# A change to a kernel

A Trainium2 kernel in Tile. Each change is traced through the code before it is run; then its result is given, and at the end why.

## The inputs

From the reference program:

~~~python
D_MODEL = 1024
BATCH = 1
SEQ = 256
DEPTH = 2
EPS = 1e-6
NEG_INF = -1e30
HEAD_DIM = 64
ATT_HEADS = 8
ATT_WIDTH = ATT_HEADS * HEAD_DIM
MOBA_BLOCK = 256
MOBA_TOPK = 3
MOBA_Q_CHUNK = 32
ROPE_THETA = 10000.0
CONV_WIDTH = 256
CONV_GROUPS = 4
CONV_KERNEL = 31
GLA_HEADS = 4
GLA_DK = 64
GLA_DV = 64
GLA_KWIDTH = GLA_HEADS * GLA_DK
GLA_VWIDTH = GLA_HEADS * GLA_DV
GLA_GATE_RANK = 16
GLA_TAU = 16.0
GLA_CHUNK = 64
MIX_WIDTH = ATT_WIDTH + CONV_WIDTH + GLA_VWIDTH
IN_WIDTH = 3 * ATT_WIDTH + 2 * CONV_WIDTH + 2 * GLA_KWIDTH + 2 * GLA_VWIDTH + GLA_GATE_RANK
D_FF = 2816
FFN_RES = 0.5
N_MOD = 9
CHUNK = 64
N_MEM = 256
Q_BLOCK = 128
NORM_EPS = 1e-6
NEG_INF_2 = -1e30
A_HEADS = 4
A_DK = 128
A_DV = 128
A_QK = A_HEADS * A_DK
A_V = A_HEADS * A_DV
SHORT_CONV = 4
B_WIDTH = 512
B_BLOCKS = 8
B_BLOCK_DIM = B_WIDTH // B_BLOCKS
B_CONV = 4
LRU_C = 8.0
C_HEADS = 4
C_DK = 64
C_DV = 2 * C_DK
D_HEADS = 4
Q_LORA = 256
KV_LORA = 128
D_NOPE = 64
D_ROPE = 32
D_DV = 128
X_HEADS = 4
def setup_inputs(seed=0):
    out = dict(first_inputs(seed))
    for name, value in second_inputs(seed + 1).items():
        if name != "x":
            out[name + "_2"] = value
    return out
def setup_inputs(seed=0):
    import zlib
    import numpy as np
    out = dict(_drawn_inputs(seed))
    spreads = {}
    factors = {'ffn1_norm': 4.182,
     'mix_norm': 3.017,
     'q_norm': 8.0,
     'k_norm': 8.0,
     'conv_b': 7.437,
     'conv_norm_g': 5.67,
     'conv_norm_b': 8.0,
     'gla_gate_b': 7.625,
     'gla_out_norm': 7.562,
     'ffn2_norm': 4.762,
     'norm_mix_2': 5.161,
     'norm_x_2': 8.0,
     'norm_mem_2': 8.0,
     'x_q_norm_2': 8.0,
     'x_k_norm_2': 8.0,
     'norm_ffn_2': 5.277,
     'ev_o_norm_2': 8.0,
     'ev_conv_b_b_2': 2.903,
     'ev_gate_a_b_2': 8.0,
     'ev_gate_x_b_2': 8.0,
     'od_c_q_norm_2': 8.0,
     'od_c_k_norm_2': 8.0,
     'od_lam_q1_2': 64.0,
     'od_lam_k1_2': 64.0,
     'od_c_sub_norm_2': 64.0,
     'od_q_lat_norm_2': 8.0,
     'od_kv_lat_norm_2': 8.0,
     'od_d_q_norm_2': 21.365,
     'od_d_k_norm_2': 8.0,
     'od_lam_q2_2': 3.559,
     'od_lam_k2_2': 3.521}
    for name, (base, spread) in spreads.items():
        noise = np.random.default_rng([zlib.crc32(name.encode()), seed]).standard_normal(out[name].shape)
        drawn = base * np.exp(spread * noise) if base else spread * noise
        out[name] = __import__('jax').numpy.asarray(drawn.astype(out[name].dtype))
    for name, factor in factors.items():
        out[name] = (out[name] * factor).astype(out[name].dtype)
    return out
~~~

## The kernel

This version passes the check below. Parts that the changes do not touch are left out, as marked.

~~~python
import math
from contextlib import ExitStack, contextmanager
import numpy as np
import concourse.bass as bass
import concourse.tile as tile
from concourse import mybir
F32 = mybir.dt.float32
F32R = mybir.dt.float32r
BF16 = mybir.dt.bfloat16
I32 = mybir.dt.int32
AF = mybir.ActivationFunctionType
ALU = mybir.AluOpType
AX = mybir.AxisListType
PSUM = bass.MemoryType.PSUM
P = 128
S = 256
D = 1024
NK = D // P
FF = 2816
NF = FF // P
PIECE = 8
PPT = 2
EPS = 1e-6
NEG = -1e30
SET_LN_EXP = 6
N_TILES = 275
GRAIN = 3
BANKS = {"pj": 4, "sc": 2, "ms": 2}
def _ceil(a, b):
    return -(-a // b)
def _fm(a):
    return a.reshape(-1, P).T
def _two(a):
    return np.tile(a, 2).reshape(P, 1)
def _rows(a):
    return np.tile(a.reshape(1, -1), (P, 1))
def _taps(a):
    t, c = a.shape
    return a.T.reshape(c // P, P, t).transpose(1, 0, 2).reshape(P, -1)
def _col96(a):
    out = np.zeros((P, 1), a.dtype)
    out[:96, 0] = a
    return out
COLS = (
    [(f"{n}{l}", n, l, _fm, 8) for l in range(2) for n in ("ffn1_norm", "mix_norm", "ffn2_norm")]
    + [(f"ada_b{l}", "ada_b", l, _fm, 72) for l in range(2)]
    + [(f"{n}{l}", n, l, _two, 1) for l in range(2) for n in ("q_norm", "k_norm", "gla_out_norm")]
    + [(f"conv_w{l}", "conv_w", l, _taps, 62) for l in range(2)]
    + [(f"{n}{l}", n, l, _fm, 2) for l in range(2) for n in ("conv_b", "conv_norm_g", "conv_norm_b", "gla_gate_b")]
    + [(f"{n}{l}", n + "_2", l, _fm, 8) for l in range(2) for n in ("norm_mix", "norm_x", "norm_mem", "norm_ffn")]
    + [(f"{n}{l}", n + "_2", l, _fm, 1) for l in range(2) for n in ("x_q_norm", "x_k_norm")]
    + [("ev_conv_qkv", "ev_conv_qkv_2", 0, _taps, 48), ("ev_conv_b_w", "ev_conv_b_w_2", 0, _taps, 16)]
    + [(n, n + "_2", 0, _fm, 4) for n in ("ev_conv_b_b", "ev_gate_a_b", "ev_gate_x_b", "ev_lru_l")]
    + [("ev_o_norm", "ev_o_norm_2", 0, _fm, 1)]
    + [(n, n + "_2", 0, _rows, 4) for n in ("ev_a_log", "ev_dt_bias")]
    + [(n, n + "_2", 0, _two, 1) for n in ("od_c_q_norm", "od_c_k_norm")]
    + [(n, n + "_2", 0, _rows, 64) for n in ("od_lam_q1", "od_lam_k1", "od_lam_q2", "od_lam_k2")]
    + [("od_c_sub_norm", "od_c_sub_norm_2", 0, _fm, 1), ("od_q_lat_norm", "od_q_lat_norm_2", 0, _fm, 2)]
    + [("od_kv_lat_norm", "od_kv_lat_norm_2", 0, _fm, 1)]
    + [(n, n + "_2", 0, _col96, 1) for n in ("od_d_q_norm", "od_d_k_norm")]
)
COL_AT = {}
_at = 0
for _c in COLS:
    COL_AT[_c[0]] = (_at, _c[4])
    _at += _c[4]
N_COLS = _at
def _constants():
    i = np.arange(P)
    same = (i[:, None] // 64) == (i[None, :] // 64)
    half = np.zeros((P, P), np.float32)
    for m in range(P):
        if m % 64 < 32:
            half[m + 32, m] = -1.0
        else:
            half[m - 32, m] = 1.0
    quarter = np.zeros((P, P), np.float32)
    for m in range(64, 96):
        if m % 32 < 16:
            quarter[m + 16, m] = -1.0
        else:
            quarter[m - 16, m] = 1.0
    f32 = np.float32
    scan = np.ones((P, S), f32)
    scan[:, ::64] = 0.0
    inv = f32(1.0) / np.power(f32(10000.0), np.arange(0, 64, 2, dtype=f32) / f32(64))
    inv2 = np.power(f32(10000.0), -(np.arange(16, dtype=f32) / f32(16)))
    parts = {
        "ident": np.eye(P),
        "b64": same / 64.0,
        "half": half,
        "quarter": quarter,
        "upto": same & (i[:, None] <= i[None, :]),
        "same": same,
        "cneg": -1.0 * (i[:, None] % 64 < np.arange(64)[None, :]),
        "cid": 1.0 * (i[:, None] % 64 == np.arange(64)[None, :]),
        "causal": np.where(i[None, :] <= i[:, None], 0.0, NEG),
        "chunked": np.where(i[None, :] // 64 <= i[:, None] // 64, 0.0, NEG),
        "upto_neg": np.where(same & (i[:, None] <= i[None, :]), 0.0, NEG),
        "scan": scan,
        "inv": inv[i % 32].reshape(P, 1),
        "inv2": inv2[i % 16].reshape(P, 1),
    }
    at, out = {}, []
    n = 0
    for k, v in parts.items():
        at[k] = (n, v.shape[1])
        n += v.shape[1]
        out.append(v.astype(np.float32))
    return np.ascontiguousarray(np.concatenate(out, 1)), at
CONSTS, CONST_AT = _constants()
def _pack_block(inp, desc, out):
    if desc is None:
        return
    name, layer, row, pieces = desc
    w = inp[name][layer]
    for to, frm, width in pieces:
        out[:, to : to + width] = w[row : row + P, frm : frm + width]
class Thread:
    def __init__(self, gen):
        self.gen, self.done, self.value = gen, False, None
    def step(self):
        try:
            next(self.gen)
        except StopIteration as e:
            self.done, self.value = True, e.value
        return self.done
class Kernel:
    def __init__(self, ctx, tc, aps):
        self.tc, self.nc, self.ctx, self.aps = tc, tc.nc, ctx, aps
        self.uid = 0
        self.order = []
        self.nblk = self.npiece = 0
        self.ready = []
        pool = lambda name, bufs, **kw: ctx.enter_context(tc.tile_pool(name=name, bufs=bufs, **kw))
        self.cp = pool("const", 1)
        self.xp = pool("x", 1)
        self.xs = pool("xs", 1)
        self.rawp = pool("raw", 3)
        self.wp = pool("w", 6)
        self.pps = pool("pps", 8, space=PSUM)
        self.ph = None
        self.live = dict.fromkeys(BANKS, 0)
    def t(self, pool, shape, dtype, tag, bufs=None):
        self.uid += 1
        kw = {} if bufs is None else {"bufs": bufs}
        return pool.tile(shape, dtype, tag=tag, name=f"{tag}_{self.uid}", **kw)
    def w(self, tag, shape=(P, S), dtype=F32, bufs=None):
        if bufs is None:
            bufs = 2
            if tuple(shape) == (P, S) and dtype == F32:
                tag, bufs = "s", self.shorts
        return self.t(self.ph, list(shape), dtype, tag, bufs)
    def bank(self, tag="ms"):
        self.live[tag] += 1
        return self.t(self.pps, [P, 512], F32, tag, BANKS[tag])
    def free(self, n=1, tag="pj"):
        self.live[tag] -= n
    def room(self, n=1, tag="pj"):
        for _ in range(200):
            if self.live[tag] + n <= BANKS[tag]:
                break
            yield
    @contextmanager
    def phase(self, name, shorts=14):
        old = self.ph
        self.live = dict.fromkeys(BANKS, 0)
        self.shorts = shorts
        with self.tc.tile_pool(name=name, bufs=1, reuse_waits="tile") as p:
            self.ph = p
            yield
        self.ph = old
    def col(self, name, i=0, n=None):
        at, width = COL_AT[name]
        return self.cols[:, at + i : at + (width if n is None else i + n)]
    def const(self, name):
        at, n = CONST_AT[name]
        return self.cst[:, at : at + n]
    def tables(self, which=SET_LN_EXP):
        nc = self.nc
        load = mybir.InstLoadActFuncSet(name=nc.get_next_instruction_name(), act_func_set_id=which, ins=[], outs=[])
        self.tc.keep_in_program_order(nc.scalar.add_instruction(load))
    def setup(self):
        nc, cp = self.nc, self.cp
        self.cols = self.t(cp, [P, N_COLS], F32, "cols")
        nc.sync.dma_start(self.cols, self.aps["cols"])
        self.cst = self.t(cp, [P, CONSTS.shape[1]], F32, "cst")
        nc.sync.dma_start(self.cst, self.aps["consts"])
        self.eps = self.t(cp, [P, 1], F32, "eps")
        nc.vector.memset(self.eps, EPS)
        self.ones = self.t(cp, [P, P], F32, "ones")
        nc.vector.memset(self.ones, 1.0)
        self.cneg, self.cid = self.const("cneg"), self.const("cid")
        self.bf = {}
        for n in ("ident", "causal", "chunked", "upto_neg"):
            b = self.t(cp, [P, P], BF16, "bf_" + n)
            nc.vector.tensor_copy(b, self.const(n))
            self.bf[n] = b
    def load_fm(self, name, pool, tag, bufs=None):
        out = []
        for k in range(NK):
            x = self.t(pool, [P, S], F32, f"{tag}{k}", bufs)
            self.nc.sync.dma_start(x, self.aps[name][k * P : (k + 1) * P])
            out.append(x)
        return out
    def _piece(self):
        nc = self.nc
        q = self.npiece % PPT
        if q == 0:
            assert self.npiece // PPT < N_TILES
            self.raw = self.t(self.rawp, [P, PPT, PIECE * P], F32, "raw")
            nc.sync.dma_start(self.raw, self.aps["wstream"][self.npiece // PPT].rearrange("p (a b) -> p a b", a=PPT))
        wh = self.t(self.wp, [P, PIECE * P], F32R, "wh")
        wl = self.t(self.wp, [P, PIECE * P], F32R, "wl")
        src = self.raw[:, q, :]
        nc.scalar.activation(wh, src, AF.Copy)
        nc.vector.tensor_tensor(wl, src, wh, op=ALU.subtract)
        self.npiece += 1
        self.ready.append((wh, wl))
    def block(self, name, layer, row, col, n=1):
        if self.nblk % PIECE + n > PIECE:
            pad = PIECE - self.nblk % PIECE
            self.order += [None] * pad
            self.nblk += pad
        i = self.nblk
        while self.npiece * PIECE < min(i + n + 2 * PIECE, N_TILES * PPT * PIECE):
            self._piece()
        for j in range(n):
            self.order.append((name, layer, row, ((0, col + j * P, P),) if isinstance(col, int) else col))
        self.nblk += n
        wh, wl = self.ready[i // PIECE]
        o = (i % PIECE) * P
        return wh[:, o : o + n * P], wl[:, o : o + n * P]
    def mm(self, out, lhsT, rhs, start=True, stop=True):
        self.nc.tensor.matmul(out, lhsT, rhs, start=start, stop=stop, skip_group_check=True)
    def mm3(self, out, a, b, start, stop):
        self.mm(out, a[0], b[0], start, False)
        self.mm(out, a[0], b[1], False, False) if a[0].shape[1] == P else self.mm(out, a[1], b[0], False, False)
        self.mm(out, a[1], b[0], False, stop) if a[0].shape[1] == P else self.mm(out, a[0], b[1], False, stop)
    def split(self, src, tag, bufs=2, pool=None):
        hi = self.t(pool or self.ph, [P, S], F32R, tag + "h", bufs)
        lo = self.t(pool or self.ph, [P, S], F32R, tag + "l", bufs)
        self.nc.scalar.activation(hi, src, AF.Copy)
        self.nc.vector.tensor_tensor(lo, src, hi, op=ALU.subtract)
        return hi, lo
    def split_h(self, src, k):
        hi = self.t(self.xs, [P, S], F32R, f"xh{k}")
        lo = self.t(self.xs, [P, S], F32R, f"xl{k}")
        self.nc.scalar.activation(hi, src, AF.Copy)
        self.nc.vector.tensor_tensor(lo, src, hi, op=ALU.subtract)
        return hi, lo
    def weave(self, main):
        self.threads = []
        m = Thread(main)
        while not m.done or self.threads:
            if not m.done:
                m.step()
            for t in list(self.threads):
                if t.step():
                    self.threads.remove(t)
        return m.value
    def start(self, gen):
        t = Thread(gen)
        self.threads.append(t)
        return t
    def join(self, *threads):
        while not all(t.done for t in threads):
            yield
    def g_proj(self, h, name, layer, col, nk=NK, tag="pj"):
        if tag == "pj":
            yield from self.room()
        ps = self.bank(tag)[:, :S]
        for k in range(nk):
            self.mm3(ps, self.block(name, layer, k * P, col), h[k], k == 0, k == nk - 1)
            if k % GRAIN == GRAIN - 1:
                yield
        return ps
    def proj(self, *args, **kw):
        g = self.g_proj(*args, **kw)
        while True:
            try:
                next(g)
            except StopIteration as e:
                return e.value
    def g_proj_tok(self, h, name, layer, col, n, nk=NK):
        yield from self.room(2)
        ps = [self.bank("pj")[:, : n * P] for _ in range(2)]
        for k in range(nk):
            wh, wl = self.block(name, layer, k * P, col, n)
            for t in range(2):
                xh, xl = (a[:, t * P : (t + 1) * P] for a in h[k])
                self.mm(ps[t], xh, wh, k == 0, False)
                self.mm(ps[t], xh, wl, False, False)
                self.mm(ps[t], xl, wh, False, k == nk - 1)
                if n == 4 or t:
                    yield
        return ps
    def token_norm(self, x, gain, shift=None):
        nc = self.nc
        acc = None
        ps = self.bank()[:, :S]
        for k in range(NK):
            sq = self.w("sq")
            nc.scalar.activation(sq, x[k], AF.Square)
            if 0 < k < NK - 2:
                s = self.w("sqa")
                nc.vector.tensor_tensor(s, acc, sq, op=ALU.add)
                sq = s
            acc = sq
            if k >= NK - 3:
                self.mm(ps, self.ones, acc, k == NK - 3, k == NK - 1)
        r = self.w("rs")
        nc.scalar.activation(r, ps, AF.Ln, bias=self.eps, scale=1.0 / D)
        nc.scalar.activation(r, r, AF.Exp, scale=-0.5)
        out = []
        for k in range(NK):
            u = self.w("u")
            nc.vector.scalar_tensor_tensor(u, x[k], gain[:, k : k + 1], r, op0=ALU.mult, op1=ALU.mult)
            hi = self.t(self.xs, [P, S], F32R, f"xh{k}")
            lo = self.t(self.xs, [P, S], F32R, f"xl{k}")
            if shift is None:
                nc.scalar.activation(hi, u, AF.Copy)
                nc.vector.tensor_tensor(lo, u, hi, op=ALU.subtract)
            else:
                nc.scalar.activation(hi, u, AF.Identity, bias=shift[:, k : k + 1])
                nc.vector.scalar_tensor_tensor(lo, u, shift[:, k : k + 1], hi.bitcast(F32), op0=ALU.add, op1=ALU.subtract)
            out.append((hi, lo))
        return out
    def g_rstd(self, srcs, ones, scale, parts=slice(0, P)):
        nc = self.nc
        sqs = []
        for src, rows in srcs:
            sq = self.w("rsq")
            nc.scalar.activation(sq[rows], src, AF.Square)
            sqs.append(sq)
        yield
        ss = self.bank()[:, :S]
        for n, sq in enumerate(sqs):
            self.mm(ss[parts], ones, sq[parts], n == 0, n == len(sqs) - 1)
        yield
# ... lines 341 to 345 left out
    def g_rms(self, ps, ones, scale, gain, parts=slice(0, P), free=0):
        r = yield from self.g_rstd([(ps, parts)], ones, scale, parts)
        out = self.w("rms")
        self.nc.vector.scalar_tensor_tensor(out[parts], ps, gain, r[parts], op0=ALU.mult, op1=ALU.mult)
        self.free(free)
        return out
    def residual(self, ps, x, f, gate):
        y = x[f]
        if gate is None:
            self.nc.vector.tensor_tensor(y, ps, x[f], op=ALU.add)
        else:
            self.nc.vector.scalar_tensor_tensor(y, ps, gate[:, f : f + 1], x[f], op0=ALU.mult, op1=ALU.add)
        return y
    def accumulators(self):
        b = [self.bank("pj") for _ in range(4)]
        return [b[f % 4][:, (f // 4) * S : (f // 4 + 1) * S] for f in range(NK)]
# ... lines 362 to 388 left out
    def ffn(self, x, wi, wo, layer, gain, shift=None, gate=None, between=None):
        nc = self.nc
        with self.phase(f"ffn{self.uid}"):
            h = self.token_norm(x, gain, shift)
            acc = self.accumulators()
# ... lines 394 to 415 left out
    def silu_c(self):
        nc = self.nc
        self.cact = self.t(self.adap, [P, D], F32, "cact")
        nc.sync.dma_start(self.cact, self.aps["c"].partition_broadcast(P))
        nc.scalar.activation(self.cact, self.cact, AF.Silu)
    def ada_tile(self, layer, t):
        nc = self.nc
        raw = self.t(self.adap, [P, D], F32, "adaraw", 2)
        nc.sync.dma_start(raw, self.aps["adastream"][layer * 72 + t])
        nc.vector.scalar_tensor_tensor(raw, raw, 1.0, self.cact, op0=ALU.mult, op1=ALU.mult,
                                       accum_out=self.mod[layer][t // 8][:, t % 8 : t % 8 + 1])
    def ada_finish(self, layer, i):
        nc = self.nc
        m = self.mod[layer][i]
        at = COL_AT[f"ada_b{layer}"][0] + 8 * i
        nc.vector.tensor_tensor(m, m, self.cols[:, at : at + 8], op=ALU.add)
        norm = ("ffn1_norm", "mix_norm", "ffn2_norm")[i // 3]
        if i % 3 == 1:
            nc.vector.scalar_tensor_tensor(m, m, 1.0, self.col(f"{norm}{layer}"), op0=ALU.add, op1=ALU.mult)
        elif i % 3 == 2 and i != 5:
            nc.vector.tensor_scalar(m, m, 0.5, None, op0=ALU.mult)
        return m
    def make_ada(self, layer, first, last):
        for i in range(first, last):
            self.mod[layer][i] = self.t(self.adap, [P, 8], F32, f"mod{layer}_{i}")
            for t in range(8 * i, 8 * i + 8):
                self.ada_tile(layer, t)
                yield
            self.ada_finish(layer, i)
    def rope_tables(self, name, inv, tag):
        nc = self.nc
        with self.phase("rope" + tag):
            pi = self.w("pi", dtype=I32, bufs=1)
            nc.sync.dma_start(pi, self.aps[name].partition_broadcast(P))
# ... lines 450 to 470 left out
    def g_rope(self, qs, cos, sin, perm, parts=slice(0, P), bufs=None):
        nc = self.nc
        ps = self.bank()
        for n, q in enumerate(qs):
            self.mm(ps[parts, n * S : (n + 1) * S], perm[parts, parts], q[parts], n == 0, True)
        outs = []
        for q in qs:
# ... lines 478 to 487 left out
    def g_softmax(self, heads, scale, mask, bias=None):
# ... lines 489 to 492 left out
        for q, k in heads:
            sc = self.bank("sc")
            for t, (a, b) in enumerate(spans):
                self.mm(sc[:, a:b], q[:, t * P : (t + 1) * P], k[:, : b - a], t == 0, mask is None or bias is not None)
                if mask is not None and bias is None:
                    self.mm(sc[:, b - P : b], self.bf["ident"], mask, False, True)
            scs.append(sc)
            yield
        for sc in scs:
# ... lines 502 to 506 left out
            for t, (a, b) in enumerate(spans):
                nc.vector.tensor_reduce(mx[:, t : t + 1], src[:, a:b], axis=AX.X, op=ALU.max, negate=True)
            nc.vector.tensor_scalar(mx, mx, scale, None, op0=ALU.mult)
            out.append((src, mx))
# ... lines 511 to 523 left out
    def g_weigh(self, ps, spans, vs, po, parts=(slice(0, P),)):
# ... lines 525 to 540 left out
        for v, pts, out in zip(vs, ptss, outs):
            self.mm(out, v[0], pts[:, :S], True, False)
        for v, pts, out in zip(vs, ptss, outs):
            if full:
                self.mm(out, v[1], pts[:, S:512], False, True)
            else:
                self.mm(out[:, P:S], v[1], pts[:, S : S + P], False, True)
        yield
    def g_attend(self, heads, vs, scale, mask, po, parts=(slice(0, P),)):
        res, spans = yield from self.g_softmax(heads, scale, mask)
        for e, sm in res:
            for t, (a, b) in enumerate(spans):
                self.nc.vector.tensor_scalar(e[:, a:b], e[:, a:b], sm[:, t : t + 1], None, op0=ALU.mult)
        yield
        yield from self.g_weigh([e for e, _ in res], spans, vs, po, parts)
    def mixer(self, x, l):
        with self.phase(f"mix{l}", 22):
            self.n_e = 4
            return self.weave(self.g_mixer(x, l))
    def g_mixer(self, x, l):
        nc = self.nc
        W = "mix_w_in"
# ... lines 563 to 644 left out
    def g_gla_gate(self, cg, l, i):
# ... lines 646 to 658 left out
        G = self.w("gG")
# ... lines 660 to 670 left out
    def g_gla(self, cq, ck, vt, gate, sr, l, i):
# ... lines 672 to 688 left out
        for hh in range(2):
            rows = slice(64 * hh, 64 * hh + 64)
            pa = self.bank("sc")[:, :S]
            for t in range(2):
                c = slice(t * P, (t + 1) * P)
                self.mm(pa[:, c], kt[rows, c], qt[rows, c], t == 0, True)
            A = self.w("gA")
            nc.vector.tensor_tensor(A.rearrange("p (a b) -> p a b", a=2), pa.rearrange("p (a b) -> p a b", a=2),
# ... lines 697 to 723 left out
        on = yield from self.g_rms(po, self.const("b64"), 1.0, self.col(f"gla_out_norm{l}"), free=1)
        nc.vector.tensor_tensor(on, on, sr, op=ALU.mult)
        return self.split(on, "oc")
    def g_pair(self, pq, pk, va, l, i):
        b64 = self.const("b64")
        q = yield from self.g_rms(pq, b64, 1.0, self.col(f"q_norm{l}"), free=1)
        k = yield from self.g_rms(pk, b64, 1.0, self.col(f"k_norm{l}"), free=1)
        q, k = yield from self.g_rope([q, k], *self.rope1, self.const("half"))
        r = [slice(64 * n, 64 * n + 64) for n in range(2)]
        po = []
        vs = [[va[t][:, i * P + 64 * n : i * P + 64 * n + 64] for t in range(2)] for n in range(2)]
        yield from self.g_attend([(q[a], k[a]) for a in r], vs, 0.125, self.bf["causal"], po, r)
        return self.split(po[0], "oa", 4)
    def mem_kv(self, mem, l):
        with self.phase(f"mem{l}", 12):
            return self.weave(self.g_mem_kv(mem, l))
    def g_mem_kv(self, mem, l):
        nc = self.nc
        W = "x_wkv_2"
        h = self.token_norm(mem, self.col(f"norm_mem{l}"))
        ks, vs = [], []
        def key(ps, i):
            r = yield from self.g_rstd([(ps, slice(0, P))], self.ones, 1.0 / P)
            kk = self.t(self.cp, [P, S], F32, f"memk{l}_{i}")
            self.free()
            nc.vector.scalar_tensor_tensor(kk, ps, self.col(f"x_k_norm{l}"), r, op0=ALU.mult, op1=ALU.mult)
            ks.append(kk)
# ... lines 751 to 759 left out
    def cross(self, x, l):
        with self.phase(f"cross{l}", 16):
            self.n_e = 3
            return self.weave(self.g_cross(x, l))
# ... lines 764 to 766 left out
        def head(ps, i):
            q = yield from self.g_rms(ps, self.ones, 1.0 / P, self.col(f"x_q_norm{l}"), free=1)
            po = []
            yield from self.g_attend([(q, ks[i])], [[v[:, i * P : (i + 1) * P] for v in vs]], P**-0.5, None, po)
            return self.split(po[0], "xo", 4)
# ... lines 772 to 792 left out
    def softplus(self, out, z, shape):
        nc = self.nc
        a, u, v = self.w("spa", shape), self.w("spu", shape), self.w("spv", shape)
        nc.scalar.activation(a, z, AF.Abs)
        nc.scalar.activation(a, a, AF.Exp, scale=-1.0)
        nc.vector.tensor_scalar(u, a, 1.0, None, op0=ALU.add)
        nc.scalar.activation(v, u, AF.Ln)
        nc.vector.tensor_scalar(u, u, -1.0, None, op0=ALU.add)
        nc.vector.tensor_tensor(a, a, u, op=ALU.subtract)
        nc.vector.tensor_tensor(v, v, a, op=ALU.add)
        nc.vector.scalar_tensor_tensor(out, z, 0.0, v, op0=ALU.max, op1=ALU.add)
    def even(self, x):
        with self.phase("even", 22):
            return self.weave(self.g_even(x))
    def g_even(self, x):
        nc = self.nc
        W = "ev_w_in_2"
# ... lines 810 to 831 left out
        def short(ps, n, i):
            y = yield from self.g_conv4(ps, self.col("ev_conv_qkv", 4 * (n + i), 4), None)
            nc.scalar.activation(y, y, AF.Silu)
            return y
        def operands(i):
            out = []
            for n in (0, 4, 8):
                ps = yield from self.g_proj(h, W, 0, (n + i) * P)
                out.append(self.start(short(ps, n, i)))
            ps = yield from self.g_proj(h, W, 0, 1536 + i * P)
            sz = self.w("sz", bufs=4)
            nc.scalar.activation(sz, ps, AF.Silu)
            self.free()
            yield from self.join(*out)
            self.tables()
            return [t.value for t in out] + [sz]
# ... lines 848 to 867 left out
    def g_gates(self, pb):
# ... lines 869 to 887 left out
        for t in range(2):
            self.mm(pc[:, t * 4 : t * 4 + 4], self.const("upto"), g[:, t, :], t == 0, True)
        for t in range(2):
            self.mm(pc[:, 8 + t * 4 : 12 + t * 4], self.const("same"), g[:, t, :], False, True)
        yield
        ncum = self.w("ncum", (P, 8), bufs=1)
# ... lines 894 to 903 left out
        for i in range(4):
            pr = self.bank()[:, :S]
            for t in range(2):
                self.mm(pr[:, t * P : (t + 1) * P], g[:, t, i : i + 1].broadcast_to([P, P]), self.const("upto"), t == 0, True)
            e = self.w("ecr", bufs=4)
            nc.scalar.activation(e, pr, AF.Exp)
            ecr.append(e)
            yield
            for t in range(2):
                self.mm(pr[:, t * P : (t + 1) * P], self.bf["ident"], self.bf["upto_neg"], False, True)
            d = self.w("dec", (P, 2, 64), bufs=4)
            for t in range(2):
# ... lines 916 to 922 left out
    def g_lru_gates(self, ps, lruw, lc, half, i):
        nc = self.nc
        y = yield from self.g_conv4(ps, self.col("ev_conv_b_w", 4 * i, 4), self.col("ev_conv_b_b", i, 1))
        pr = self.bank()
        self.mm(pr[:, :S], lruw[:, i * P : (i + 1) * P], y, True, True)
        self.mm(pr[:, S:], lruw[:, (4 + i) * P : (5 + i) * P], y, False, True)
        yield
        r = self.w("lr", bufs=4)
# ... lines 931 to 957 left out
    def g_delta(self, ops, gates, i):
# ... lines 959 to 972 left out
        for t in range(2):
            self.mm(pb[:, t * P : (t + 1) * P], beta[:, t, i : i + 1].broadcast_to([P, P]), ident, t == 0, True)
        yield
        kb, qd = self.w("kb"), self.w("qd")
# ... lines 977 to 980 left out
        for t, n, rows, cc in chunks:
            self.mm(pk[rows, t * 64 : t * 64 + 64], kn[:, cc], kb[:, cc], t == 0, True)
        for t, n, rows, cc in chunks:
            self.mm(pk[rows, P + t * 64 : P + t * 64 + 64], kn[:, cc], qn[:, cc], False, True)
        pt = self.bank()
        for t in range(2):
# ... lines 987 to 990 left out
        NT = self.w("NT", (P, 2, 64))
# ... lines 992 to 1009 left out
        for t, n, rows, cc in chunks:
            self.mm(pn[rows, t * 64 : t * 64 + 64], NT[rows, t, :], ident[rows, rows], t == 0, True)
        pw = self.w("pw", (P, 2, 2, 64), bufs=4)
        nc.scalar.activation(pw[:, :, 0, :], two(pn[:, :P]), AF.Copy)
        nc.vector.tensor_copy(pw[:, :, 1, :], NT)
        yield
        for it in range(5):
            pp = self.bank("sc")[:, :S].rearrange("p (t h c) -> p t h c", t=2, h=2)
            for t, n, rows, cc in chunks:
                self.mm(pp[rows, t, 0, :], pw[rows, t, 1, :], pw[rows, t, 0, :], t == 0, True)
            if it < 4:
                for t, n, rows, cc in chunks:
                    self.mm(pp[rows, t, 1, :], pw[rows, t, 0, :], pw[rows, t, 1, :], False, True)
            pw = self.w("pw", (P, 2, 2, 64), bufs=4)
            if it < 4:
# ... lines 1025 to 1029 left out
            for t, n, rows, cc in chunks:
                self.mm(pa[rows, t * 64 : t * 64 + 64], pw[rows, t, 0, :], acc[rows, t, :], t == 0, True)
            new = self.w("acc", (P, 2, 64), bufs=4)
            nc.vector.tensor_tensor(new, two(pa), acc, op=ALU.add)
# ... lines 1034 to 1036 left out
        for t, n, rows, cc in chunks:
            self.mm(pu[rows, t * P : (t + 1) * P], acc[rows, t, :], x2[rows, t * P : (t + 1) * P], t == 0, True)
        for n in range(2):
            for t in range(2):
                rows, cc = halves[n], slice(t * P + 64 * n, t * P + 64 * n + 64)
                bank = pw_ if n == 0 else pu
                self.mm(bank[:, S + t * 64 : S + t * 64 + 64], x1[rows, t * P : (t + 1) * P], acc[rows, t, :], n == 0 and t == 0, True)
        u, wT = self.w("u2"), self.w("wT", (P, 2, 2, 64))
        nc.scalar.activation(wT[:, :, 0, :], two(pw_[:, S : S + P]), AF.Copy)
# ... lines 1046 to 1051 left out
        for c, (t, n, rows, cc) in enumerate(chunks):
# ... lines 1053 to 1063 left out
            if n:
                self.mm(po[:, tok], vn, qk[:, tok], False, True)
            if c < 3:
                pst = self.bank()[:, :P]
# ... lines 1068 to 1076 left out
        on = yield from self.g_rms(po, self.ones, 1.0 / P, self.col("ev_o_norm"), free=1)
        nc.vector.tensor_tensor(on, on, sz, op=ALU.mult)
        return self.split(on, "ya", 4)
    def odd(self, x):
        with self.phase("odd", 20):
            self.n_e = 6
            return self.weave(self.g_odd(x))
    def g_odd(self, x):
        nc = self.nc
        W = "od_w_in_2"
# ... lines 1087 to 1096 left out
        def kv_latent():
            kv = yield from self.g_rms(pkv, self.ones, 1.0 / P, self.col("od_kv_lat_norm"), free=1)
            return self.split(kv, "kv")
# ... lines 1100 to 1130 left out
        far = self.w("far", (P, P), bufs=1)
        nc.vector.tensor_scalar(far, self.const("chunked"), -1e4, None, op0=ALU.mult)
        nc.vector.tensor_tensor(dist[:, :P], dist[:, :P], far, op=ALU.add)
        nc.vector.tensor_tensor(dist[:, 2 * P :], dist[:, 2 * P :], far, op=ALU.add)
        pv = yield from self.g_proj_tok(h, W, 0, 1024, 4)
        vc = []
        for t in range(2):
            a = self.w("vc", (P, 512))
            nc.scalar.activation(a, pv[t], AF.Copy)
            self.free()
            vc.append(a)
        yield from self.join(kv, ql, krot)
        kv, ql, krot = kv.value, ql.value, krot.value[0]
        yield from self.room(2)
        pv = self.bank("pj"), self.bank("pj")
        for n in range(4):
            wh, wl = self.block("od_w_ukv_2", 0, 0, ((0, n * 192 + 64, P),))
            for t in range(2):
                ps = pv[t][:, n * P : (n + 1) * P]
                xh, xl = (a[:, t * P : (t + 1) * P] for a in kv)
                self.mm(ps, xh, wh, n == 0, False)
                self.mm(ps, xh, wl, False, False)
                self.mm(ps, xl, wh, False, True)
            yield
        vd = []
        for t in range(2):
            a = self.w("vd", (P, 512))
            nc.scalar.activation(a, pv[t], AF.Copy)
            self.free()
            vd.append(a)
        for i in range(4):
            yield from self.room(2)
            pq = self.bank("pj")[:, :S]
            for kk in range(2):
                self.mm3(pq, self.block("od_w_uq_2", 0, kk * P, ((0, i * 96, 96),)), ql[kk], kk == 0, kk == 1)
            pk = self.bank("pj")[:, :S]
            self.mm3(pk, self.block("od_w_ukv_2", 0, 0, ((0, i * 192, 64),)), kv, True, True)
            o[4 + i] = self.start(self.g_latent_head(pq, pk, kr, krot, vd, i))
            yield
            q = yield from self.g_proj(h, W, 0, i * P)
            k = yield from self.g_proj(h, W, 0, 512 + i * P)
            o[i] = self.start(self.g_diff(q, k, vc, dist, lm, sub, i))
        return (yield from self.g_out(o, [4, 5, 6, 0, 1, 2, 7, 3], "od_w_out_2", 0, x))
    def g_q_latent(self, pq):
        r = yield from self.g_rstd([(p, slice(0, P)) for p in pq], self.ones, 1.0 / 256)
        out = []
        for i in range(2):
            a = self.w("qlat")
            self.nc.vector.scalar_tensor_tensor(a, pq[i], self.col("od_q_lat_norm", i, 1), r, op0=ALU.mult, op1=ALU.mult)
            out.append(self.split(a, "ql"))
            self.free()
        yield
        return out
    def g_latent_head(self, pq, pk, kr, krot, vd, i):
        nc = self.nc
        r96, rr = slice(0, 96), slice(64, 96)
        gk = self.col("od_d_k_norm")
        o96 = self.ones[r96, r96]
        qn = yield from self.g_rms(pq[r96], o96, 1.0 / 96, self.col("od_d_q_norm")[r96], r96, free=1)
        rot = yield from self.g_rope([qn], *self.rope2, self.const("quarter"), rr)
        nc.vector.tensor_copy(qn[rr], rot[0][rr])
        sq = self.w("rsq")
        nc.scalar.activation(sq[:64], pk[:64], AF.Square)
        nc.scalar.activation(sq[rr], kr[rr], AF.Square)
        yield
        ss = self.bank()[:, :S]
        self.mm(ss[r96], o96, sq[r96])
        yield
        r = self.w("rs")
        nc.scalar.activation(r[r96], ss[r96], AF.Ln, bias=self.eps[r96], scale=1.0 / 96)
        nc.scalar.activation(r[r96], r[r96], AF.Exp, scale=-0.5)
        yield
        kd = self.w("dk")
        nc.vector.scalar_tensor_tensor(kd[:64], pk[:64], gk[:64], r[:64], op0=ALU.mult, op1=ALU.mult)
        nc.vector.tensor_tensor(kd[rr], krot[rr], r[rr], op=ALU.mult)
        self.free()
        yield
        po = []
        yield from self.g_attend([(qn[r96], kd[r96])], [[a[:, i * P : (i + 1) * P] for a in vd]], 96**-0.5,
                                 self.bf["chunked"], po)
        return self.split(po[0], "yd", 4)
    def g_diff(self, pq, pk, vc, dist, lm, sub, i):
        nc = self.nc
        b64 = self.const("b64")
        q = yield from self.g_rms(pq, b64, 1.0, self.col("od_c_q_norm"), free=1)
        k = yield from self.g_rms(pk, b64, 1.0, self.col("od_c_k_norm"), free=1)
        yield
        slope = 2.0 ** (-8.0 * (i + 1) / 4)
        r = [slice(64 * n, 64 * n + 64) for n in range(2)]
        res, spans = yield from self.g_softmax([(q[a], k[a]) for a in r], 0.125, self.bf["chunked"], (dist, -8.0 * slope))
        (e1, s1), (e2, s2) = res
        nc.vector.tensor_scalar(s2, s2, lm, None, op0=ALU.mult)
        for t, (a, b) in enumerate(spans):
            nc.vector.tensor_scalar(e2[:, a:b], e2[:, a:b], s2[:, t : t + 1], None, op0=ALU.mult)
            nc.vector.scalar_tensor_tensor(e1[:, a:b], e1[:, a:b], s1[:, t : t + 1], e2[:, a:b],
                                           op0=ALU.mult, op1=ALU.subtract)
        yield
        po = []
        yield from self.g_weigh([e1], spans, [[a[:, i * P : (i + 1) * P] for a in vc]], po)
        on = yield from self.g_rms(po[0], self.ones, 1.0 / P, sub)
        return self.split(on, "yc", 4)
    def run(self, stop=None):
        nc = self.nc
        self.setup()
        self.mod = [[None] * 9, [None] * 9]
        ada_ctx = ExitStack()
        self.adap = ada_ctx.enter_context(self.tc.tile_pool(name="ada", bufs=1))
        with self.phase("small"):
            raw = self.w("smallraw", (P, 320), bufs=1)
            nc.sync.dma_start(raw, self.aps["smallw"])
            self.smallh = self.t(self.cp, [P, 320], F32R, "smallh")
            self.smalll = self.t(self.cp, [P, 320], F32R, "smalll")
            nc.scalar.activation(self.smallh, raw, AF.Copy)
            nc.vector.tensor_tensor(self.smalll, raw, self.smallh, op=ALU.subtract)
        self.gatew = self.t(self.cp, [16, 2 * S], F32, "gatew")
        nc.sync.dma_start(self.gatew, self.aps["gatew"])
        self.silu_c()
        self.rope1 = self.rope_tables("positions", self.const("inv"), "1")
        self.rope2 = self.rope_tables("positions_2", self.const("inv2"), "2")
        x = self.load_fm("xT", self.xp, "x")
        memp = ExitStack()
        mp = memp.enter_context(self.tc.tile_pool(name="memp", bufs=1))
        mem = self.load_fm("memT", mp, "mem", 1)
        self.tables()
        for _ in self.make_ada(0, 0, 2):
            pass
        self.mem = [self.mem_kv(mem, l) for l in range(2)]
        memp.close()
        done = lambda name: name == stop
        steps = None
        def between(gen, per):
            left = [0.0]
            def go(j):
                left[0] += per
                while left[0] >= 1.0:
                    left[0] -= 1.0
                    next(gen, None)
            return go
        for l in range(2):
            m = self.mod[l]
            if l == 0:
                gen = self.make_ada(0, 2, 9)
            x = self.ffn(x, "ffn1_w_in", "ffn1_w_out", l, m[1], m[0], LazyGate(self, l, 2),
                         between(gen, 56 / 22) if l == 0 else None)
            if l == 0:
                for _ in gen:
                    pass
            if done(f"f1_{l}"):
                break
            x = self.mixer(x, l)
            if done(f"mx_{l}"):
                break
            if l == 0:
                gen = self.make_ada(1, 0, 9)
            x = self.ffn(x, "ffn2_w_in", "ffn2_w_out", l, m[7], m[6], m[8], between(gen, 72 / 22) if l == 0 else None)
            if l == 0:
                for _ in gen:
                    pass
            if done(f"f2_{l}"):
                break
        else:
            ada_ctx.close()
            ada_ctx = ExitStack()
            for l in range(2):
                x = self.even(x) if l == 0 else self.odd(x)
                if done(f"m2_{l}"):
                    break
                x = self.cross(x, l)
                if done(f"xa_{l}"):
                    break
                x = self.ffn(x, "ffn_w_in_2", "ffn_w_out_2", l, self.col(f"norm_ffn{l}"))
                if done(f"f3_{l}"):
                    break
        for k in range(NK):
            nc.sync.dma_start(self.aps["out_0_dram"][k * P : (k + 1) * P], x[k])
        ada_ctx.close()
class LazyGate:
    def __init__(self, kernel, layer, i):
        self.k, self.layer, self.i = kernel, layer, i
    def __getitem__(self, key):
        return self.k.mod[self.layer][self.i][key]
def build(stop=None):
    import concourse.bacc as bacc
    nc = bacc.Bacc("TRN2", target_bir_lowering=False, num_devices=1)
    shapes = {
        "wstream": ((N_TILES, P, PPT * PIECE * P), F32),
        "adastream": ((144, P, D), F32),
        "cols": ((P, N_COLS), F32),
        "consts": (CONSTS.shape, F32),
        "c": ((D,), F32),
        "xT": ((D, S), F32),
        "memT": ((D, S), F32),
        "positions": ((S,), I32),
        "positions_2": ((S,), I32),
        "smallw": ((P, 320), F32),
        "gatew": ((16, 2 * S), F32),
        "lruw": ((P, 8 * P), F32),
    }
    aps = {n: nc.dram_tensor(n, s, dt, kind="ExternalInput").ap() for n, (s, dt) in shapes.items()}
    aps["out_0_dram"] = nc.dram_tensor("out_0_dram", (D, S), F32, kind="ExternalOutput").ap()
    with tile.TileContext(nc) as tc, ExitStack() as ctx:
        k = Kernel(ctx, tc, aps)
        k.run(stop)
    return nc, k.order
def arrays(inp, order):
    inp = {n: np.asarray(a) for n, a in inp.items()}
    stream = np.zeros((N_TILES, P, PPT * PIECE * P), np.float32)
    for i, desc in enumerate(order):
        t, b = divmod(i, PPT * PIECE)
        _pack_block(inp, desc, stream[t, :, b * P : (b + 1) * P])
    ada = inp["ada_w"].transpose(0, 2, 1).reshape(144, P, D)
    small = [inp["mix_w_in"][l][:, 3072:3088].reshape(NK, P, 16).transpose(1, 0, 2).reshape(P, -1) for l in range(2)]
    small.append(inp["ev_w_in_2"][0][:, 2048:2056].reshape(NK, P, 8).transpose(1, 0, 2).reshape(P, -1))
    lru = np.zeros((P, 8, P), np.float32)
    for n, name in enumerate(("ev_gate_a_w_2", "ev_gate_x_w_2")):
        for b in range(8):
            o = 64 * (b % 2)
            lru[o : o + 64, 4 * n + b // 2, o : o + 64] = inp[name][0][b]
    return {
        "wstream": stream,
        "adastream": np.ascontiguousarray(ada),
        "cols": np.ascontiguousarray(np.concatenate([f(inp[src][l]) for _, src, l, f, _ in COLS], 1)),
        "consts": CONSTS,
        "c": np.ascontiguousarray(inp["c"][0]),
        "xT": np.ascontiguousarray(inp["x"][0].T),
        "memT": np.ascontiguousarray(inp["mem_2"][0].T),
        "positions": np.ascontiguousarray(inp["positions"][0]),
        "positions_2": np.ascontiguousarray(inp["positions_2"][0]),
        "smallw": np.ascontiguousarray(np.concatenate(small, 1)),
        "gatew": np.ascontiguousarray(np.concatenate([inp["gla_gate_w"][0], inp["gla_gate_w"][1]], 1)),
        "lruw": lru.reshape(P, 8 * P),
    }
def kernel(**inputs):
    from concourse.bass_utils import run_bass_kernel_spmd
    nc, order = build()
    r = run_bass_kernel_spmd(nc, [arrays(inputs, order)], core_ids=[0])
    out = np.asarray(r.results[0]["out_0_dram"])
    return np.ascontiguousarray(out.T)[None]
~~~

## The check

Each version is built for the chip and then run in the instruction-level simulator with its race detector on. The run must end, and the outputs must be finite and agree with the reference within bounds. A version can fail by a data race, a semaphore race, a deadlock, NaN or inf, wrong values, a read of memory that it has not written, or a refusal by the build. The simulator fills memory that was never written with NaN and refuses most reads of bytes that still belong to an earlier tile. Tile gives a tile its slot at its first write; tiles of one tag take their slots in the order in which the code first writes them, while other ready work may be reordered; a deadlock over slots is found when the kernel is built.

## Change 1, to the kernel above

~~~diff
--- before.py
+++ after.py
@@ -1328,7 +1328,7 @@
     }
     aps = {n: nc.dram_tensor(n, s, dt, kind="ExternalInput").ap() for n, (s, dt) in shapes.items()}
     aps["out_0_dram"] = nc.dram_tensor("out_0_dram", (D, S), F32, kind="ExternalOutput").ap()
-    with tile.TileContext(nc) as tc, ExitStack() as ctx:
+    with tile.TileContext(nc, linearize=True) as tc, ExitStack() as ctx:
         k = Kernel(ctx, tc, aps)
         k.run(stop)
     return nc, k.order
~~~

### Trace

1. One hunk. `tile.TileContext(nc)` becomes `tile.TileContext(nc, linearize=True)`. No shape, operand, index or `bufs` count changes. It touches the scheduling order, and through it every rotating tag, among them SBUF "s", "raw", "wh", "wl", "xh*", and PSUM "pj", "sc", "ms".

2. The Trainium skill does not say what `linearize` does. The name points to issue in traced order. On that reading, a tile's first write needs a free slot at its place in the trace. If all slots are held by tiles with readers traced later, a slot cycle forms, which the build reports as deadlock. Question: does any tag exceed its `bufs` in trace order?

3. Semaphores and values. Tile still derives waits from each tile's access history. The trace is the same, so each read keeps its writer and each matmul its `start` flag. No operand is new, so legality is unchanged.

4. PSUM total: 4 + 2 + 2 = 8 banks, matching `pool("pps", 8, space=PSUM)`.

5. Tag "pj". `room` yields while `self.live[tag] + n <= BANKS[tag]` is false, and `bank` counts up. `g_rms` traces its last read of `ps` before `self.free(free)`. In `key`, `self.free()` precedes the `scalar_tensor_tensor` reading `ps`, but no yield lies between, so no other thread can write a new bank first. `room` gives up after 200 yields without error; in `g_odd` the frees come within about ten yields per head. In `ffn`, `accumulators` takes all four, after `phase` has reset `live`. The guard was written so that trace order fits four slots.

6. Tag "raw", 3 slots. One tile feeds pieces q=0 and q=1; tile n+1 is written by DMA after both splits of tile n are traced. One is live at a time.

7. Tags "wh"/"wl", 6 slots. `while self.npiece * PIECE < i + n + 2 * PIECE`: at i=0, n=1 the bound is 17, giving pieces 0 to 2. At i=8 the bound is 25, adding piece 3, with piece 0 already read. At i=12, n=4 the bound is 32, still pieces up to 3. The last piece is 549, capped by 275·2·8 = 4400. Every printed caller passes the block to matmuls before the next `block` call. Three pieces are live against six slots.

8. Tag "s" in `token_norm`, with 12 slots in `mem_kv`. For k=0 `sq`; for k=1..5 `sq` and `s`; for k=6, 7 `sq`: 13 tiles, each dead after the next add or matmul. Matmuls run at k=5, 6, 7. Tile 13 reuses the slot of tile 1, read at k=1. Then `r` lives over eight `u` tiles, 9 at most. This fits.

9. Tag "ms", 2 banks, no `room` call. In `g_rstd`, `ss` is written by `self.mm`, then `yield`, then read in left-out lines; `g_latent_head` prints the same shape: mm, yield, `Ln`. In `weave` each thread steps once per round. With threads A, B, C: if all three write `ss` in one round, C's write needs A's slot, whose `Ln` is traced a round later. If they are staggered, A reads before C writes. In `g_odd` trip i, `g_latent_head(i)` starts, then two `g_proj` calls with yields at k=2 and 5 each, then `g_diff(i)` starts, and the next latent head starts in the same round unless `room(2)` waits. That is two threads aligned, exactly 2 banks; an older thread in its final `g_rms` could be a third.

10. `g_gates` holds `pr` across a yield, and `g_lru_gates` does the same; `g_delta` takes `pt`, `pst` from "ms". Their overlap is in left-out lines.

11. Tag "sc", 2 banks. `g_softmax` with two heads takes both, yielding between, before any `tensor_reduce`. `g_diff` holds two and `g_latent_head` one; in `g_mixer`, `g_pair` and `g_gla` compete. Lines 489 to 492, where a guard would stand, are left out, as is any `free(tag="sc")`. Both `room` and `free` accept a tag.

12. An excess in steps 9 to 11 is a deadlock only if the blocked write stands ahead of the releasing read's own inputs. For "ms", C's matmul waits on A's `Ln` on ScalarE, which needs A's earlier matmul. Under a strict single order this still counts as a missing slot; under per-engine order it resolves, unless ScalarE work ahead of that `Ln` needs a matmul behind C's. The deciding lines (g_rstd, g_softmax, g_weigh, g_mixer, g_even, g_delta) are left out.

13. Weighing. Every count that the printed lines allow closes: "pj" by `yield from self.room()`, the weight stream at 3 of 6, "s" at 9 of 12. No excess is shown for certain. The riskiest access is the unguarded `ss = self.bank()[:, :S]` under interleaved threads, limited by the single `yield` before its read. A slot deadlock at build is the main possible fault; a pass is forecast, narrowly.

Verdict before the run: it passes the check (chance of passing: 52 in 100).

### Result

The version deadlocked.

~~~text
DeadlockException: Deadlock detected!
Tile ms_903_4556 (needed by I-4557, InstMatmult from kernel.py::235) is waiting for a slot of tag 'ms' of pool 'pps' (bufs=2); all of that tag's slots are held by ms_896_4533, ms_897_4541.
If the tiles on a line above must be live at the same time, raise bufs= for their tag or give some of them another tag.
  line 1365, in kernel: nc, order = build()
  line 1331, in build: with tile.TileContext(nc, linearize=True) as tc, ExitStack() as ctx:
~~~

## Trying a fix

Steps 9 and 12 found it: under strict trace order a third bank is missing. `ms_896` and `ms_897` hold both slots of `bufs=2` while `ms_903`, at `self.mm`, waits; likely woven threads. With all eight banks taken, the repair belongs in `weave`.

~~~diff
--- before.py
+++ after.py
@@ -122,5 +122,5 @@
     def step(self):
         try:
-            next(self.gen)
+            self.idle = next(self.gen)
         except StopIteration as e:
             self.done, self.value = True, e.value
@@ -161,5 +161,5 @@
             if self.live[tag] + n <= BANKS[tag]:
                 break
-            yield
+            yield True
     @contextmanager
     def phase(self, name, shorts=14):
@@ -257,5 +257,8 @@
                 m.step()
             for t in list(self.threads):
-                if t.step():
+                for _ in range(100):
+                    if t.step() or t.idle:
+                        break
+                if t.done:
                     self.threads.remove(t)
         return m.value
@@ -266,5 +269,5 @@
     def join(self, *threads):
         while not all(t.done for t in threads):
-            yield
+            yield True
     def g_proj(self, h, name, layer, col, nk=NK, tag="pj"):
         if tag == "pj":
~~~

A thread now runs until it ends or waits in `room` or `join`, so the reads of its "ms" banks are traced before another thread writes one. `g_diff` then likely needs two banks, its output and `ss`. Remaining risks are a left-out stretch that holds three by itself, a thread that waits while holding a bank, and another tag's excess that this fault hid. No slot count changes. A pass is somewhat more likely than not. Chance of passing: 66 in 100.

The patched version passed the check.

The run bears out the interleaving and keeps `linearize=True`; the patched version was not run on a chip. It cures the fault with more order than needed: between its waits, and for up to 100 steps, a started thread no longer interleaves with the others, whatever tag it uses. A `room` guard on "ms", with the `free` calls that it needs, would be narrower but was not tried. "A thread now runs until it ends or waits" omits `range(100)`, and `m.step()` still takes the main generator one step a round. The message does not say which generators held the two banks. The forecast for `g_diff` rests on left-out lines. The four hunks were not tested separately.

## Why change 1 failed

With `linearize=True` the runs fit a hold to traced order: a tile's first write that finds every slot taken cannot wait for a reader traced behind it. The limit comes from `BANKS`, and no printed line calls `room` for "ms". Before the change the scheduler could move a holder's ready reader ahead of the blocked matmul, so these lines depended on reordering.

On a chip. The build stops while the instructions are being ordered, so no program exists and nothing reaches a chip.

The trace in hindsight. Steps 12 and 13 went wrong, and so did one sentence of step 9. Step 2 took traced order as the reading, and step 9 found the mechanism but left the third thread open. Its sentence "If they are staggered, A reads before C writes" does not hold in general: `weave` stepped the threads in list order, so a C that stands before A in the list can write a round later and still be traced ahead of A's read.

Step 12 opened with a false condition, that an excess deadlocks "only if the blocked write stands ahead of the releasing read's own inputs"; in traced order it is enough that the blocked write stands ahead of the releasing read itself. Its sentence on a strict single order was right, but beside it stood "under per-engine order it resolves", a reading that step 2 had not adopted.

Step 13 called the access "limited by the single `yield` before its read". That yield bounds how long a bank is held, not how many threads hold one, and it lets other threads write "ms" first. Step 13 also said that every count "closes", although step 9 had left one open. The printed code showed `g_odd` starting eight threads in its loop with no printed join between them.

The "sc" doubt of step 11 is not what the message reports. The patched version keeps the lines of `g_softmax` but also interleaves them less, so its pass does not settle that doubt for the old interleaving. The counts in steps 4, 7 and 8 hold.

To carry over. When a change restricts Tile's freedom to reorder, count for each tag the tiles written whose last read is still to come in trace order, across all interleaved generators, against its `bufs`. A tag with no guard and a `yield` between write and last read is an open deadlock risk until that count is closed.
